# A change to a kernel

A Trainium2 kernel in Tile. Each change is traced through the code before it is run; then its result is given, and at the end why.

## The inputs

From the reference program:

~~~python
D_MODEL = 1024
BATCH = 1
SEQ = 512
DEPTH = 2
GRID_W = 64
CTX_LEN = 256
EPS = 1e-6
ROPE_THETA = 10000.0
F32 = jnp.float32
A_HEADS = 4
A_QK_DIM = 64
A_V_DIM = 2 * A_QK_DIM
A_WIDTH = A_HEADS * A_V_DIM
A_PROJ = 2 * (A_HEADS * 2 * A_QK_DIM) + A_WIDTH
Q_BLOCK = 128
B_HEADS = 8
B_HEAD = 64
B_WIDTH = B_HEADS * B_HEAD
B_DECAY_LORA = 64
B_AAA_LORA = 64
B_GATE_LORA = 128
B_GN_EPS = 64e-5
B_PROJ = 3 * B_WIDTH + B_DECAY_LORA + B_AAA_LORA + B_GATE_LORA
C_HEADS = 8
C_HEAD = 64
C_WIDTH = C_HEADS * C_HEAD
C_GROUPS = 2
C_REP = C_HEADS // C_GROUPS
C_STATE = 128
C_CONV = 5
C_CHUNK = 128
C_CONV_DIM = C_WIDTH + 2 * C_GROUPS * C_STATE
C_PROJ = C_WIDTH + C_CONV_DIM + 2 * C_HEADS
D_HEADS = 4
D_KEY = 64
D_VAL = 128
D_WIDTH = D_HEADS * D_VAL
D_GATE_LORA = 16
D_GATE_TAU = 16.0
D_CHUNK = 64
D_PROJ = 2 * D_HEADS * D_KEY + 2 * D_WIDTH + D_GATE_LORA
MLP_HIDDEN = 4 * D_MODEL
EVEN_IN = A_PROJ + B_PROJ
ODD_IN = C_PROJ + D_PROJ
MIX_WIDTH = A_WIDTH + B_WIDTH
def setup_inputs(seed=0):
    out = dict(first_inputs(seed))
    for name, value in second_inputs(seed + 1).items():
        if name != "x":
            out[name + "_2"] = value
    return out
def setup_inputs(seed=0):
    import zlib
    import numpy as np
    out = dict(_drawn_inputs(seed))
    spreads = {}
    factors = {'l0_norm1': 3.143,
     'l0_lam_q1': 5.303,
     'l0_lam_q2': 64.0,
     'l0_lam_k2': 4.719,
     'l0_subln': 4.041,
     'l0_w2_f': 8.0,
     'l0_w2_b': 8.0,
     'l0_a0': 8.0,
     'l0_k_k': 3.154,
     'l0_k_a': 3.374,
     'l0_lnx_w': 6.487,
     'l0_lnx_b': 24.279,
     'l1_conv_b': 7.195,
     'l1_d_skip': 200.0,
     'l1_ssm_norm': 16.884,
     'l1_gk_b_f': 8.0,
     'l1_gk_b_b': 8.0,
     'l1_gla_norm': 25.55,
     'b_gate_2': 24.375,
     'conv_b_2': 7.882,
     'l0_norm2': 2.887,
     'l1_norm2': 4.316,
     'l1_dt_bias_f': 21.744,
     'l1_a_log_b': 30.248,
     'l1_a_log_f': 8.0,
     'l1_dt_bias_b': 8.0}
    for name, (base, spread) in spreads.items():
        noise = np.random.default_rng([zlib.crc32(name.encode()), seed]).standard_normal(out[name].shape)
        drawn = base * np.exp(spread * noise) if base else spread * noise
        out[name] = __import__('jax').numpy.asarray(drawn.astype(out[name].dtype))
    for name, factor in factors.items():
        out[name] = (out[name] * factor).astype(out[name].dtype)
    return out
~~~

## The kernel

This version passes the check below. Parts that the changes do not touch are left out, as marked.

~~~python
import math
from contextlib import ExitStack
import numpy as np
import concourse.bacc as bacc
import concourse.bass as bass
import concourse.tile as tile
from concourse import mybir
from concourse.bass_utils import run_bass_kernel_spmd
F32 = mybir.dt.float32
F32R = mybir.dt.float32r
AF = mybir.ActivationFunctionType
ALU = mybir.AluOpType
AX = mybir.AxisListType
PSUM = bass.MemoryType.PSUM
ADD, SUB, MUL, MAX, MIN = ALU.add, ALU.subtract, ALU.mult, ALU.max, ALU.min
P = 128
D = 1024
NL, NC_, NT = 512, 256, 768
CTX, LAT = slice(0, 256), slice(256, 768)
K8 = [(k, k) for k in range(8)]
def _cols(v):
# ... lines 22 to 25 left out
    return np.ascontiguousarray(out.reshape(n, P).T)
# ... lines 27 to 33 left out
def _tT(x):
    n, d = x.shape
    return np.ascontiguousarray(x.T.reshape(d // P, P, n).transpose(1, 0, 2))
# ... lines 37 to 40 left out
def _vec_items(i):
    it = [("c2", np.stack([_cols(i["c_ctx"]), _cols(i["c"])], -1).reshape(P, 16))]
    for l in (0, 1):
        for n in ("mod_b", "norm1", "norm2"):
            it.append((f"{n}{l}", _cols(i[f"l{l}_{n}"])))
    for n in ("w0_f", "w0_b", "a0", "k_k", "k_a", "r_k", "lnx_w", "lnx_b", "mu", "subln"):
        it.append((n, _cols(i["l0_" + n])))
    it.append(("conv_w", np.concatenate([_cols(i["l1_conv_w"][k]) for k in range(5)], 1)))
    it.append(("conv_b", _cols(i["l1_conv_b"])))
    it.append(("dt_b", _cols(np.concatenate([i["l1_dt_bias_f"], i["l1_dt_bias_b"]]))))
    it.append(("a_log", np.tile(np.concatenate([i["l1_a_log_f"], i["l1_a_log_b"]]).reshape(1, 16), (P, 1))))
    it.append(("d_skip", _cols(np.repeat(i["l1_d_skip"], 64))))
    for n in ("ssm_norm", "gk_b_f", "gk_b_b", "gla_norm"):
        it.append((n, _cols(i["l1_" + n])))
    for l in range(2):
        for n in ("norm1", "norm2", "b_gate", "conv_b"):
            it.append((f"{n}2{l}", _cols(i[n + "_2"][l])))
        it.append((f"conv_w2{l}", np.concatenate([_cols(i["conv_w_2"][l][k]) for k in range(3)], 1)))
    it.append(("norm_f", _cols(i["norm_f_2"])))
    it.append(("fnorm", _cols(i["final_norm"])))
    it.append(("lam", np.concatenate([_cols(i["l0_lam_" + n]) for n in ("q1", "k1", "q2", "k2")], 1)))
    return it
def layout(i):
# ... lines 64 to 69 left out
    A = {"cv": np.ascontiguousarray(np.concatenate([a for _, a in items], 1))}
# ... lines 71 to 101 left out
def consts():
    C = {"ident": np.eye(P, dtype=np.float32)}
# ... lines 104 to 113 left out
    sg = np.where((np.arange(64) % 32) < 16, -1.0, 1.0).astype(np.float32)[:, None]
    C["rcos"] = np.tile(np.cos(ang).astype(np.float32), (2, 1))
    C["rsin"] = np.tile((np.sin(ang) * sg).astype(np.float32), (2, 1))
    a = np.arange(64)
    lo = (a[:, None] > a[None, :]).astype(np.float32)
    blk = lambda b: (a[:, None] // b == a[None, :] // b).astype(np.float32)
    levels = (blk(4), blk(16) - blk(4), 1.0 - blk(16))
    two = lambda m: np.tile(m, (2, 1))
    diag = lambda m: np.kron(np.eye(2, dtype=np.float32), m)
    mk = [two(np.eye(64, dtype=np.float32))]
    for d in range(2):
        L = lo if d == 0 else lo.T
        i = np.eye(64, dtype=np.float32)
        mk += [two(L.T + i), two(L.T), two(L.T + i), two(L.T * blk(4))]
        mk += [diag(L * m) for m in levels[1:]]
    C["mk"] = np.concatenate(mk, 1)
    C["hsum"] = (np.arange(P)[:, None] // 64 == np.arange(P)[None, :] // 64).astype(np.float32)
    sm = np.ones((P, NT), np.float32)
    sm[:, 0::64] = 0.0
    C["scm"] = sm
    lv = [two(2.0 * np.eye(64, dtype=np.float32))]
    for s in (32, 16, 8, 4, 2, 1):
        m = blk(2 * s) * ((a[:, None] // s) % 2 == 0) * ((a[None, :] // s) % 2 == 1)
        lv.append(two(m + m.T))
    C["lev"] = np.concatenate(lv, 1)
    p = np.arange(P)
    tri = (p[:, None] <= p[None, :]).astype(np.float32)
    C["tri"] = np.concatenate([tri, tri.T], 1)
    C["neg"] = np.concatenate([(1.0 - tri) * -1e30, (1.0 - tri.T) * -1e30], 1)
# ... lines 143 to 194 left out
class Plan:
# ... lines 196 to 202 left out
        self.end = 0.0
        for n, e in (("tensor", "pe"), ("vector", "dve"), ("scalar", "act"), ("gpsimd", "pool"), ("sync", "sp")):
            setattr(self, n, Lane(getattr(nc, n), e, self))
    def places(self, x):
# ... lines 207 to 210 left out
        if name not in self.mem:
# ... lines 212 to 214 left out
            if len(ring) >= b:
                old = self.mem[ring[-b]]
                m[None] = max([old[None]] + [max(v[0], v[2]) for k, v in old.items() if k is not None])
# ... lines 218 to 221 left out
        lo = hi = x.offset % pitch if pitch > 1 else x.offset
# ... lines 223 to 229 left out
        meet = [v for k, v in m.items() if k is not None and k[0] <= hi and lo <= k[1] and k[2] < key[3] and p < k[3]]
# ... lines 231 to 264 left out
    def load_after(self, behind, dst, src):
        r = self.scalar.dma_start(dst, src)
        if behind is not None:
# ... lines 268 to 270 left out
    def note(self, e, op, a, k):
        args = list(a) + [v for v in k.values()]
        aps = [x for x in args if hasattr(x, "ap") and hasattr(x, "tensor")]
        outs = [aps[0]] + ([k["accum_out"]] if k.get("accum_out") is not None else [])
        t = self.at[e]
        lat = lambda src: (SAME[src] if src == eng else TO_PE[src] if eng == "pe" else DELAY[src])
# ... lines 277 to 279 left out
        for x in aps:
            r = self.places(x)
            if r is None:
                continue
            meet, own = r
            w = any(x is o for o in outs)
# ... lines 286 to 322 left out
    def run(self, *streams):
        live = [Stream(*g, 0.0) if isinstance(g, tuple) else Stream(g, 0, 0.0) for g in streams]
        while live:
            now = self.at["pe"]
            can = []
            for s in live:
                if s.live or s.rest:
                    continue
                if s.cond is not None:
# ... lines 332 to 340 left out
            if r is self:
                live.remove(s)
                p = s.parent
                if p is not None:
# ... lines 345 to 355 left out
    def start(p, live, at):
        while p.rest and p.live < p.depth:
            live.append(Stream(p.rest.pop(0), p.prio, at, p))
# ... lines 359 to 383 left out
    for _ in g:
# ... lines 385 to 392 left out
class Kern:
    def __init__(self, tc, A, out):
        self.tc, self.nc, self.A, self.out = tc, Plan(tc), A, out
# ... lines 396 to 408 left out
    def _load(self):
        while len(self.raws) < 2 and self.todo:
            n, i = self.todo.pop(0)
            src = self.A[n][i]
# ... lines 413 to 440 left out
    def gemm(self, w, x, kts, pieces, f=0, first=True, last=True):
# ... lines 442 to 444 left out
        mm = self.nc.tensor.matmul
# ... lines 446 to 460 left out
    def bank(self):
        return self.pg.tile([P, 512], F32, tag="g", name=self.nm("g"), bufs=self.gb)
# ... lines 463 to 466 left out
    def small(self, shape, tag, bufs=2, dt=F32):
        return self.kp.tile(shape, dt, tag=tag, name=self.nm(tag), bufs=bufs)
    def build(self):
        nc, tc, A = self.nc, self.tc, self.A
# ... lines 471 to 518 left out
    def setup(self):
# ... lines 520 to 524 left out
        self.ident = self.cp.tile([P, P], F32, name="ident")
# ... lines 526 to 532 left out
        self.cs = self.cp.tile([P, 8, 2], F32, name="c2s")
# ... lines 534 to 539 left out
        ps = self.pmod.tile([P, 512], F32, tag="mod", name=self.nm("pmod"), bufs=1)
# ... lines 541 to 555 left out
        ps = self.pmod.tile([P, 512], F32, tag="mod", name=self.nm("pmodT"), bufs=1)
# ... lines 557 to 596 left out
    def gains(self, l, sc, g):
# ... lines 598 to 600 left out
        nc.vector.tensor_tensor(gain, gain, g.unsqueeze(2).to_broadcast([P, 8, 2]), op=MUL)
        return gain
    def new_ss(self, n=NL, tag="ssk"):
        t = lambda a, w: self.xp.tile([P, w], F32, name=self.nm(a), tag=a, bufs=1)[:, :n]
        return [t("ssk", NT)] + ([t("ssk7", NL)] if n == NL else []) if tag == "ssk" else [t(tag, NL)]
# ... lines 606 to 616 left out
    def rstd(self, ss, scale, eps, bank=None, r=None):
        nc = self.nc
        n = ss[0].shape[1]
        r = self.tmp(n) if r is None else r
        nc.log_table()
        for a in range(0, n, 512):
            b = min(n, a + 512)
            ps = (bank or self.bank)()
# ... lines 625 to 628 left out
    def ada(self, X, H, ss, l, sh, gain, parts, cols):
# ... lines 630 to 634 left out
        def scaled(k):
            t = self.tmp(n)
            nc.vector.tensor_tensor(t, X(k), rstd, op=MUL)
            return t
        nxt = scaled(0)
        for k in range(8):
# ... lines 641 to 643 left out
            for sl, j in parts:
                nc.scalar.activation(H(0, k, sl), t[:, sl], AF.Identity, bias=mod[:, sh + k, j : j + 1], scale=gain[:, k, j : j + 1])
                nc.gpsimd.tensor_scalar(u[:, sl], t[:, sl], gain[:, k, j : j + 1], mod[:, sh + k, j : j + 1], op0=MUL, op1=ADD)
            nc.vector.tensor_tensor(H(1, k, a), u, H(0, k, a).bitcast(F32), op=SUB)
# ... lines 648 to 659 left out
    def layer0(self):
        nc, tc, A = self.nc, self.tc, self.A
        pool = lambda st, n, b=1, **k: st.enter_context(tc.tile_pool(name=n, bufs=b, **k))
        mod = self.mods[0]
        with ExitStack() as es:
            self.ntmp = 6
            X = [self.slot("X") for _ in range(2)]
            for k in range(2):
                nc.sync.dma_start(X[k][:, :, CTX], A["cT"][:, 4 * k : 4 * k + 4, :])
                nc.sync.dma_start(X[k][:, :, LAT], A["xT"][:, 4 * k : 4 * k + 4, :])
# ... lines 670 to 672 left out
            with ExitStack() as pa:
                s1 = pool(pa, "s0b", 1)
                self.kp = pool(pa, "k0")
                Xk = lambda k: X[k // 4][:, k % 4, :]
                mw = [self.slot("mw", a=1)[:, 0, :2048].rearrange("p (a b) -> p a b", a=8) for _ in range(3)]
# ... lines 678 to 681 left out
                H = [[self.slot("H", F32R, s1 if i + k == 2 else None) for k in range(2)] for i in range(2)]
# ... lines 683 to 685 left out
                def col(s, evac, ahead=True):
                    w = self.strip("win0", s, ahead)
                    pl, pc = self.bank(), self.bank()
                    for j, _ in enumerate(self.gemm(w, xx, K8, [(pl, LAT), (pc[:, :256], CTX)])):
# ... lines 690 to 697 left out
                with self.psum(4), tc.tile_pool(name="pm0", bufs=1, space=PSUM) as self.pm:
                    one = lambda: self.pm.tile([P, 512], F32, tag="m1", name=self.nm("m1"), bufs=4)
                    rw, cols, prep = self.rwkv_cols(col, done)
                    sel = self.small([P, 2], "msel", 1)
                    sel4 = self.ident.rearrange("p (a b) -> p a b", b=32)[:, :, 0:2]
# ... lines 703 to 709 left out
                    def vectors(k):
                        ps = one()
                        nc.vector.memset(ps[:, :256], 0.0)
                        for n in range(8):
                            o = 32 * (n % 4)
                            nc.tensor.matmul(ps[o : o + 2, :256], self.cs[:, n, :], mw[k % 3][:, n, :], start=n < 4, stop=n >= 4, tile_position=(0, o))
# ... lines 716 to 722 left out
                        nc.vector.tensor_tensor(mod[:, k : k + 9 : 8, :], ps[:, :4].rearrange("p (a b) -> p a b", a=2), self.cvs("mod_b0")[:, k : k + 9 : 8].unsqueeze(2).to_broadcast([P, 2, 2]), op=ADD)
                        nc.vector.tensor_scalar(gain[:, k, :], mod[:, 8 + k, :], 1.0, self.cvs("norm10", k, k + 1), op0=ADD, op1=MUL)
                    vectors(0)
                    rstd = self.rstd(ss, 1.0 / D, self.eps6, bank=one)
                    for k in range(8):
# ... lines 728 to 732 left out
                        nc.vector.tensor_tensor(H[1][k // 4][:, k % 4, :], u, H[0][k // 4][:, k % 4, :].bitcast(F32), op=SUB)
# ... lines 734 to 741 left out
                    self.consts(self.sg2, ("mk",), last)
# ... lines 743 to 745 left out
            with tc.tile_pool(name="pm1", bufs=1, space=PSUM) as self.pm, tc.tile_pool(name="pmodE", bufs=1, space=PSUM) as self.pmod, tc.tile_pool(name="k0s", bufs=1) as self.kp:
                self.ntmp, self.pace = 4, 1525
                mods = chain(*[self.mod(0, r) for r in (1, 2)])
                def paced():
                    for n, _ in enumerate(mods):
# ... lines 751 to 754 left out
            with self.psum(7), tc.tile_pool(name="k0p", bufs=1) as self.kp:
                self.ntmp = 8
                self.X = [self.slot("X") for _ in range(2)]
                for k in range(2):
                    nc.sync.dma_start(self.X[k][:, :, CTX], A["cT"][:, 4 * k : 4 * k + 4, :])
                    nc.sync.dma_start(self.X[k][:, :, LAT], A["xT"][:, 4 * k : 4 * k + 4, :])
                parts = [(LAT, 1), (CTX, 0)]
                self.run((self.wout(0, 0, oa, parts, NT, pool=self.kp), FILL), self.rwkv_post(rw))
                ob = rw["y"]
        self.open_xp()
        with self.psum(7), tc.tile_pool(name="pmodT", bufs=1, space=PSUM) as self.pmod, tc.tile_pool(name="k0t", bufs=1) as self.kp:
            self.ntmp = 6
            self.tail(0, 1, ob, parts, NT, aside=self.mods_aside(1))
            for k in range(2):
                nc.scalar.dma_start(self.xd[:, 4 * k : 4 * k + 4, :], self.X[k][:, :, LAT])
    def attn_cols(self, col, late, done):
        nc = self.nc
        q, kk, v = self.slot("q"), self.slot("k"), self.slot("v", a=6)
# ... lines 773 to 782 left out
        nc.vector.scalar_tensor_tensor(self.nlam, ex[:, 1:2], -lam_init, ex[:, 0:1], op0=ADD, op1=SUB)
        def evac_qk(f, pl, pc):
            dst = (q if f < 4 else kk)[:, f % 4, :]
            nc.vector.tensor_copy(dst[:, CTX], pc)
            raw = self.tmp(512)
            nc.scalar.copy(raw, pl)
            def finish():
# ... lines 790 to 794 left out
                nc.gpsimd.tensor_tensor(dst[:, LAT], raw, t, op=ADD)
# ... lines 796 to 806 left out
        return (q, kk, v), gen
    def natural(self, src, dst, one):
        nc = self.nc
        for a, b in ((0, 4), (4, 6)):
            ps = one()
            for t in range(a, b):
                nc.tensor.transpose(ps[:, (t - a) * P : (t - a + 1) * P], src[:, t * P : (t + 1) * P], self.ident)
            (nc.scalar.copy if a == 0 else nc.vector.tensor_copy)(dst(a, b), ps[:, : (b - a) * P].rearrange("p (a b) -> p a b", b=P))
    def attn0(self, qkv, one):
        nc = self.nc
        q, kk, v = qkv
        J = [slice(0, 64), slice(64, 128)]
        t0, seg = self.nc.at["pe"], [0]
        def pace():
            seg[0] += 1
# ... lines 822 to 828 stand in the diff
                nc.vector.tensor_tensor(ql[J[m], :], q[J[m], h, qs], Q[J[m], m, :].bitcast(F32), op=SUB)
            for m in range(2):
                nc.scalar.copy(Q[J[1 - m], m, :], ql[J[m], :])
            yield pace()
            nk = 256 if qb < 2 else 768
            e = [self.tmp(768) for _ in range(2)]
            for a in range(0, nk, 512):
                b = min(nk, a + 512)
# ... lines 837 to 845 stand in the diff
            nc.vector.tensor_scalar(mx, mx, -0.125, None, op0=MUL)
            yield pace()
            for m in range(2):
                nc.scalar.activation(e[m][:, :nk], e[m][:, :nk], AF.Exp, bias=mx[:, m : m + 1], scale=0.125, accum_out=r[:, m : m + 1])
            yield pace()
            nc.vector.reciprocal(r, r)
            nc.vector.tensor_tensor(r[:, 1:], r[:, 1:], self.nlam, op=MUL)
            yield pace()
            nc.gpsimd.tensor_scalar(e[1][:, :nk], e[1][:, :nk], r[:, 1:], 0.0, op0=MUL, op1=ADD)
            yield pace()
            nc.vector.scalar_tensor_tensor(e[0][:, :nk], e[0][:, :nk], r[:, 0:1], e[1][:, :nk], op0=MUL, op1=ADD)
            yield pace()
            wt = e[1]
            for a in range(0, nk, 512):
                b = min(nk, a + 512)
                pt = one()
# ... lines 862 to 871 stand in the diff
        def norm(h):
            nc.scalar.activation(kk[:, h, :], q[:, h, :], AF.Square)
            yield pace()
            for a in (0, 512):
                b = min(NT, a + 512)
                ps = one()
                nc.tensor.matmul(ps[:, : b - a], self.ones, kk[:, h, a:b], start=True, stop=True)
                nc.scalar.activation(kk[:, h, a:b], ps[:, : b - a], AF.Ln, bias=self.eps5, scale=1.0 / 128)
                yield pace()
            nc.scalar.activation(kk[:, h, :], kk[:, h, :], AF.Exp, scale=-0.5)
# ... lines 882 to 895 stand in the diff
    def rwkv_cols(self, col, done):
        nc = self.nc
        lora = lambda *a: self.lora(*a, bank=lambda: self.pm.tile([P, 512], F32, tag="m1", name=self.nm("m1"), bufs=4))
        cum = []
        wd = self.kp.tile([P, NT], F32, name="wd")
        sg = self.sg2.tile([P, NT], F32, name="sg")
        lw = self.lw = self.kp.tile([P, 1024], F32, name="lora0")
        om = self.kp.tile([P, 14], F32, name="om")
        hm = self.kp.tile([P, 14], F32, name="hm")
        nc.vector.tensor_scalar(om, self.cvs("mu"), -1.0, 1.0, op0=MUL, op1=ADD)
# ... lines 906 to 911 left out
        self.bvd = self.dp.tile([P, 4, NT], F32, name="bvd")
        got = {}
        def evac(f, pl, pc):
            f -= 12
            if f < 12:
                dst = got[f] = self.small([P, NT], "rkv"[f // 4], 2)
            else:
                dst = wd if f == 12 else sg
# ... lines 920 to 925 left out
            nc.scalar.mul(dst[:, CTX], pc, om[:, f : f + 1])
            nc.scalar.mul(dst[:, LAT], pl, om[:, f : f + 1])
# ... lines 928 to 930 left out
            nc.vector.scalar_tensor_tensor(dst, t, hm[:, f : f + 1], dst, op0=MUL, op1=ADD)
# ... lines 932 to 939 left out
        def head(h):
            hs = slice(h * P, (h + 1) * P)
            kx, kk, b = got[4 + h], self.small([P, NT], "kk", 2), self.small([P, NT], "bb", 2)
            sq = self.tmp()
            nc.scalar.activation(sq, kx, AF.Square, scale=self.cvs("k_k", h, h + 1))
            lora(self.hsum, sq, lambda ps, t: nc.scalar.activation(kk[:, t], ps, AF.Sqrt))
            yield
            nc.vector.tensor_scalar(kk, kk, 1e-12, None, op0=MAX)
            nc.vector.reciprocal(kk, kk)
            nc.vector.scalar_tensor_tensor(kk, kx, self.cvs("k_k", h, h + 1), kk, op0=MUL, op1=MUL)
# ... lines 950 to 953 left out
            nc.gpsimd.tensor_tensor(b, kk, a, op=MUL)
# ... lines 955 to 974 left out
            for n, t in enumerate((r, kx, v, kk, b)):
# ... lines 976 to 978 left out
    def lora(self, w, x, fn, bank=None):
        for t in (slice(0, 512), slice(512, 768)):
            ps = (bank or self.bank)()[:, : t.stop - t.start]
            self.nc.tensor.matmul(ps, w, x[:, t], start=True, stop=True)
            fn(ps, t)
    def rwkv_steps(self, rw, extra, qkv):
        nc = self.nc
        cum = rw["cum"]
        C0 = 0.5 * math.exp(-0.5)
        mm = nc.tensor.matmul
        J = [slice(0, 64), slice(64, 128)]
# ... lines 990 to 998 stand in the diff
            for j in range(2):
                nc.gpsimd.memset(dp[d][j], 1.0)
        room = [self.slot("room", a=1)[:, 0, :] for _ in range(3)]
        ARs = {}
        for n, x in enumerate(dg):
            t = self.wp.tile([P, 1024], F32, tag=("whi", "wlo")[n % 2], name=self.nm("AR"), bufs=2)
            nc.gpsimd.memset(t, 0.0)
            ARs[x] = [t[:, a : a + 512].rearrange("p (a b) -> p a b", a=2) for a in (0, 512)]
        nc.gpsimd.memset(room[0], 0.0)
        LTs, Ws, KDs, ins = {}, {}, {}, {}
        for n, x in enumerate(dg):
            t = [room[0][:, 768 * n + a : 768 * n + a + 256].rearrange("p (a b) -> p a b", a=2) for a in (0, 256, 512)]
            LTs[x], Ws[x] = t[:2], t[2]
            KDs[x] = [room[1][:, 512 * n + a : 512 * n + a + 256].rearrange("p (a b c) -> p a b c", a=2, b=2) for a in (0, 256)]
            ins[x] = room[2][:, 640 * n : 640 * n + 640].rearrange("p (n h i) -> p n h i", n=5, h=2)
        self.modrows = room[1][:, 2048:2560]
        bank = lambda: self.pm.tile([P, 512], F32, tag="m1", name=self.nm("m1"), bufs=7)
        ps1 = lambda: bank()[:, :128].rearrange("p (a b) -> p a b", a=2)
        HJ = [(h, j) for h in range(2) for j in range(2)]
# ... lines 1018 to 1028 stand in the diff
        order = [list(range(12)), [3, 2, 1, 0] + list(range(11, 3, -1))]
        S = {}
        seen, parts = {}, {}
        ended = {}
        def ct(d, g, tag, shape, bufs=1):
            return self.kp.tile([P] + shape, F32, tag=f"{tag}{d}{g}", name=self.nm(tag), bufs=bufs)
        def load(i, d, g):
            nc.scalar.dma_start(ins[d, g], self.rkv[order[d][i], g].rearrange("p n (h i) -> p n h i", h=2))
        def local(i, d, g):
            c = order[d][i]
            cs = slice(c * 64, c * 64 + 64)
            hs = slice(2 * g, 2 * g + 2)
            r, kx, v, kk, b = (ins[d, g][:, n, :, :] for n in range(5))
            Dp = dp[d][i % 2][:, hs, :]
            Din, Dex = (Dp[:, :, 1:65], Dp[:, :, 0:64]) if d == 0 else (Dp[:, :, 0:64], Dp[:, :, 1:65])
            Dc = Dp[:, :, 64:65] if d == 0 else Dp[:, :, 0:1]
            nc.scalar.activation(Din, cum[d][:, hs, cs], AF.Exp, scale=-C0)
            Di = ct(d, g, "X", [2, 64], 2)
            nc.scalar.activation(Di, cum[d][:, hs, cs], AF.Exp, scale=C0)
            AR, BK = ARs[d, g][i % 2], ct(d, g, "BK", [2, 128])
            LT, W = LTs[d, g][i % 2], Ws[d, g]
            for j in range(2):
                nc.vector.tensor_tensor(AR[J[j], :, 64 + 64 * j : 128 + 64 * j], kk[J[j]], Dex[J[j]], op=MUL)
                nc.gpsimd.tensor_tensor(AR[J[j], :, 192 * j : 192 * j + 64], r[J[j]], Din[J[j]], op=MUL)
            for j in range(2):
                nc.vector.tensor_tensor(BK[J[j], :, J[j]], b[J[j]], Di[J[j]], op=MUL)
# ... lines 1055 to 1081 stand in the diff
                nc.vector.tensor_tensor(X, I2, ps, op=SUB)
                if it == 0:
                    if i < 11:
                        load(i + 1, d, g)
                    for j in range(2):
                        nc.scalar.copy(LT[J[j], :, J[j]], G[J[j], :, j, A[j]])
# ... lines 1088 to 1095 stand in the diff
                ps = ps1()
                both(ps, LT, X)
# ... lines 1098 to 1105 stand in the diff
                    DT = XT
                yield
                for it in range(3):
                    ps = ps1()
                    both(ps, W, XT)
                    if it == 2 and l == 2:
                        for j in range(2):
                            nc.vector.tensor_tensor(LT[J[j], :, J[j]], DT[J[j]], ps[J[j]], op=SUB)
# ... lines 1114 to 1143 stand in the diff
                nc.scalar.mul(UV[J[j], :, j, :], ps[J[j]], -1.0)
            yield
            if i < 11:
                ps = ps1()
                pairs(ps, lambda h, j: KD[:, h, j, :], lambda h, j: UV[:, h, j, :])
                Sn = ct(d, g, "S", [2, 64], 2)
                if s0 is None:
                    nc.vector.tensor_tensor(Sn, ps, Dc.to_broadcast([P, 2, 64]), op=MUL)
                else:
                    nc.vector.tensor_tensor(Sn, s0, ps, op=ADD)
                    nc.vector.tensor_tensor(Sn, Sn, Dc.to_broadcast([P, 2, 64]), op=MUL)
# ... lines 1155 to 1164 stand in the diff
                nc.scalar.copy(cum[d][:, hs, cs], ps)
                seen[c, g] = d
            ended[d, g] = i + 1
            yield
        def locals_(d, g):
            load(0, d, g)
            for i in range(12):
                yield Wait(lambda: ended.get((d, g), 0) >= i - 1)
                yield from local(i, d, g)
        def states(d, g):
            for i in range(12):
                yield Wait(lambda: (i, d, g) in parts)
                yield from state(i, d, g)
        self.run((extra, 0), (self.attn0(qkv, bank), 0), *[(states(*x), 1) for x in dg], *[(locals_(*x), 2) for x in dg])
# ... lines 1179 to 1202 left out
        yield Par([part(h) for h in range(4)], 4)
    def grow(self, l, f, g, pp, parts):
        x = self.X[f // 4][:, f % 4, :]
        for (ps, t), (_, j) in zip(pp, parts):
            self.nc.vector.scalar_tensor_tensor(x[:, t], ps, self.mods[l][:, g + f, j : j + 1], x[:, t], op0=MUL, op1=ADD)
    def banks(self, parts):
        return [(self.bank()[:, : t.stop - t.start], t) for t, _ in parts]
    def wout(self, l, half, o, parts, nt, then=None, pool=None):
# ... lines 1211 to 1213 left out
        for h in range(4):
            nc.scalar.copy(hi[:, h, :], o[:, h, :])
            nc.vector.tensor_tensor(lo[:, h, :], o[:, h, :], hi[:, h, :].bitcast(F32), op=SUB)
        oo = (lambda k, t: hi[:, k, t], lambda k, t: lo[:, k, t])
        for g in range(4):
            w = self.strip(f"wout{l}", 4 * half + g)
            for f in range(2):
                pp = self.banks(parts)
                yield from self.gemm(w, oo, K8[:4], pp, f)
                self.grow(l, 2 * g + f, 16, pp, parts)
# ... lines 1224 to 1226 left out
    def tail(self, l, half, ob, parts, nt, done=None, aside=iter(())):
        nc = self.nc
        Xk = lambda k: self.X[k // 4][:, k % 4, :]
# ... lines 1230 to 1235 left out
        drain(self.wout(l, half, ob, parts, nt, then))
        H = [[self.slot("H", F32R)[:, :, :nt] for _ in range(2)] for _ in range(2)]
# ... lines 1238 to 1240 left out
        def up(f, ahead=True):
            w = self.strip(f"w1{l}", f, ahead)
            pp = self.banks(parts)
# ... lines 1244 to 1251 left out
            nc.vector.tensor_tensor(lo, t, hi.bitcast(F32), op=SUB)
            hid[f] = (hi, lo)
        def down(j):
            hx = tuple((lambda k, t, s=s: hid[4 * j + k][s][:, t]) for s in range(2))
            for g in range(4):
                w = self.strip(f"w2{l}", 4 * j + g)
                for f in range(2):
                    pp = self.banks(parts)
                    yield from self.gemm(w, hx, [(k, k) for k in range(4)], pp, f)
                    self.grow(l, 2 * g + f, 40, pp, parts)
                    if j == 7:
                        if done is None:
# ... lines 1264 to 1266 left out
        self.ada(Xk, Hk, ss, l, 24, gain, parts, [up(f, False) for f in range(2)])
# ... lines 1268 to 1274 left out
        if done is None:
            self.ss = ss
    def layer1(self):
        nc, tc, A = self.nc, self.tc, self.A
        pool = lambda st, n, b=1, **k: st.enter_context(tc.tile_pool(name=n, bufs=b, **k))
        with ExitStack() as es:
# ... lines 1281 to 1290 left out
            u, up = pr[:, :NT], pr[:, NT : NT + 512]
# ... lines 1292 to 1294 left out
            Xk = lambda k: self.X[k // 4][:, k % 4, :]
            H = [[self.slot("H", F32R) for _ in range(2)] for i in range(2)]
# ... lines 1297 to 1299 left out
            def col(s, evac, ctx=True, ahead=True, bank=None):
                w = self.strip("win1", s, ahead)
                bank = bank or self.bank
                pp = [(bank(), LAT)] + ([(bank()[:, :256], CTX)] if ctx else [])
                g = self.gemm(w, xx, K8, pp)
                yield from g
                evac(*[p for p, _ in pp])
# ... lines 1307 to 1309 left out
            natural = lambda src, dst: self.natural(src, dst, one)
# ... lines 1311 to 1313 left out
            kT = pg.tile([P, 2, NT], F32, name="kT")
# ... lines 1315 to 1330 left out
            self.ada(Xk, Hk, self.ss, 1, 0, self.gains(1, 8, self.cvs("norm11")), [(CTX, 0), (LAT, 1)], [col(0, evac_dg, ahead=False), col(1, evac_k(0), ahead=False, bank=one)])
# ... lines 1332 to 1341 left out
            def evac_conv(f):
                def ev(pl, pc=None):
                    p = self.tmp(776)
                    o = 0 if pc is not None else 260
                    if pc is not None:
# ... lines 1347 to 1356 left out
                    if f < 4:
                        dst = self.tmp()
                    elif f < 6:
                        dst = bT[:, f - 4, :]
# ... lines 1361 to 1363 left out
                    nc.vector.scalar_tensor_tensor(dst[:, LAT], p[:, 260:772], 1.0, a[:, 260:772], op0=ADD, op1=MUL)
                    nc.vector.scalar_tensor_tensor(dst[:, CTX], p[:, 0:256], 1.0, a[:, 0:256], op0=ADD, op1=MUL)
                    if f < 4:
                        nc.scalar.mul(ys[:, f, :], dst[:, LAT], self.cvs("d_skip", f, f + 1))
                        late.append(lambda: natural(dst, lambda a, b: xn[:, a:b, f * P : (f + 1) * P]))
                    else:
                        late.append(lambda: natural(dst, lambda a, b: bn[:, a:b, (f - 4) * P : (f - 3) * P]))
                return ev
            gate = {}
            def evac_silu(n, f):
                def ev(pl):
                    if n not in gate:
                        gate[n] = self.slot(n)[:, :, :NL]
                    dst = gate[n][:, f, :]
                    t = self.tmp(NL)
                    nc.scalar.activation(t, pl, AF.Tanh, scale=0.5)
                    nc.scalar.mul(dst, pl, 0.5)
                    nc.vector.scalar_tensor_tensor(dst, t, 1.0, dst, op0=ADD, op1=MUL)
# ... lines 1382 to 1429 left out
    def ssd_prep(self, u, one):
        nc = self.nc
        T = lambda n: self.kp.tile([P, 6, 16], F32, name=n)
        ps = one()[:, :96].rearrange("p (a b) -> p a b", b=16)
# ... lines 1434 to 1458 left out
        ps = one()
# ... lines 1460 to 1475 left out
    def ssd_mix(self, pool, xn, bT, bn, cT, ys, one, there):
        nc = self.nc
        small = lambda shape, tag, bufs: pool.tile(shape, F32, tag=tag, name=self.nm(tag), bufs=bufs)
# ... lines 1479 to 1488 left out
        def unit(d, g):
            hT = None
            order = [0, 1, 2, 3, 4, 5] if d == 0 else [1, 0, 5, 4, 3, 2]
            for n, c in enumerate(order):
                hs = slice(8 * d + 4 * g, 8 * d + 4 * g + 4)
                if c >= 2:
                    i0 = (c - 2) * P
                    R = one()
# ... lines 1497 to 1499 left out
                    E = small([P, 4, P], "E", 2)
# ... lines 1501 to 1503 left out
                    G = small([P, 4, P], "G", 2)
# ... lines 1505 to 1567 left out
    def gla_levels(self, pool, qT, kT, vn, cum, yg, one):
        nc = self.nc
        small = lambda shape, tag, bufs: pool.tile(shape, F32, tag=tag, name=self.nm(tag), bufs=bufs)
# ... lines 1571 to 1582 left out
        def at(x, flip=0):
# ... lines 1584 to 1622 left out
        yield Par([base(t) for t in range(2)], 2)
        yield Par(lv, 3)
        for cp in range(2):
            cs = slice(64 * cp, 64 * cp + 64)
# ... lines 1627 to 1638 left out
    def gla_carry(self, pool, qT, kT, vn, cum, yg, one):
        nc = self.nc
        small = lambda shape, tag, bufs: pool.tile(shape, F32, tag=tag, name=self.nm(tag), bufs=bufs)
        TAU = 1.0 / 16
        def carry(d):
            S = None
            order = [0, 1, 2, 3, 4, 5] if d == 0 else [1, 0, 5, 4, 3, 2]
            for n, c in enumerate(order):
                cs = slice(c * P, (c + 1) * P)
# ... lines 1648 to 1696 left out
        ps = [one() for _ in range(2)]
# ... lines 1698 to 1764 left out
        ps = self.bank()
# ... lines 1766 to 1768 left out
        nc.vector.tensor_tensor(t, t, ps, op=MUL)
# ... lines 1770 to 1776 left out
    def block2(self, l):
        nc, tc, A = self.nc, self.tc, self.A
# ... lines 1779 to 1781 left out
        with ExitStack() as es:
# ... lines 1783 to 1788 left out
            H = self.H
# ... lines 1790 to 1815 left out
            def to(dst, d):
# ... lines 1817 to 1823 left out
            J = [slice(0, 64), slice(64, 128)]
            qd = lambda p, j: ot[:, 2 + p + 4 * j, :]
            ql = lambda p: H(16 + p)
# ... lines 1827 to 1845 left out
            def evac_v(dst, p, d, key):
                def ev(ps):
                    t = self.tmp(NL)
                    nc.vector.tensor_tensor(to(t, d), nat(ps, d), nat(rs[0], d), op=MUL)
                    def fin():
                        pt = one()
# ... lines 1852 to 1884 left out
            def dil_unit(p, g, j, half, mx, dn, OV):
# ... lines 1886 to 1906 left out
                s0, s1 = sets[0][0], sets[-1][0] + 1
# ... lines 1908 to 1912 left out
                pt = one()
# ... lines 1914 to 1925 left out
            def dil(p):
                parts = []
# ... lines 1928 to 2049 left out
        with ExitStack() as es:
# ... lines 2051 to 2053 left out
            X = kp.tile([P, 8, NL], F32, name="X2")
            for k in range(8):
                nc.gpsimd.dma_start(X[:, k, :], self.xd[:, k, :])
            mm = (lambda k, t: mg(k)[:, t], lambda k, t: mg(8 + k)[:, t])
            for f in range(8):
                w = self.strip(f"wo2{l}", f)
                ps = self.bank()
                drain(self.gemm(w, mm, K8, [(ps, ALL)]))
                nc.vector.scalar_tensor_tensor(X[:, f, :], ps, 0.5, X[:, f, :], op0=MUL, op1=ADD)
                self.norm_step(f, X[:, f, :], self.cvs(f"norm22{l}", f, f + 1))
            H = self.H
# ... lines 2065 to 2092 left out
            for f in range(8):
                ps = self.bank()
                for n, (nm, j, k0, nk) in enumerate(((f"wda2{l}", 2 * f, 0, 8), (f"wda2{l}", 2 * f + 1, 8, 8), (f"wdb2{l}", f, 16, 6))):
                    w = self.strip(nm, j)
                    drain(self.gemm(w, hx, [(k, k0 + k) for k in range(nk)], [(ps, ALL)], 0, n == 0, n == 2))
# ... lines 2098 to 2112 left out
def kernel(**inputs):
    host = layout(inputs)
    nc = bacc.Bacc("TRN2", target_bir_lowering=False, num_devices=1)
    arrays, A = {}, {}
    for name, a in host.items():
        arrays[f"in_{name}_dram"] = a
        A[name] = nc.dram_tensor(f"in_{name}_dram", a.shape, mybir.dt.from_np(a.dtype), kind="ExternalInput").ap()
# ... lines 2120 to 2125 left out
~~~

## The check

Each version is built for the chip and then run in the instruction-level simulator with its race detector on. The run must end, and the outputs must be finite and agree with the reference within bounds. A version can fail by a data race, a semaphore race, a deadlock, NaN or inf, wrong values, a read of memory that it has not written, or a refusal by the build. The simulator fills memory that was never written with NaN and refuses most reads of bytes that still belong to an earlier tile. Tile gives a tile its slot at its first write; tiles of one tag take their slots in the order in which the code first writes them, while other ready work may be reordered; a deadlock over slots is found when the kernel is built.

## Change 1, to the kernel above

~~~diff
--- before.py
+++ after.py
@@ -822,7 +822,7 @@
             return Until(t0 + self.pace * seg[0])
         def unit(h, qb, K, KL):
             qs = slice(qb * P, (qb + 1) * P)
-            Q, ql = self.small([P, 2, P], "aq", 3, F32R), self.small([P, P], "aql", 2)
+            Q, ql = self.small([P, 2, P], "aq", 2, F32R), self.small([P, P], "aql", 2)
             for m in range(2):
                 nc.scalar.copy(Q[J[m], m, :], q[J[m], h, qs])
             for m in range(2):
@@ -837,9 +837,9 @@
                 for m in range(2):
                     ps = one()
                     nc.tensor.matmul(ps[:, : b - a], Q[:, m, :], K[:, m, a:b], start=True, stop=False)
-                    nc.tensor.matmul(ps[:, : b - a], Q[J[m], m, :], KL[J[m], a:b], start=False, stop=True)
+                    nc.tensor.matmul(ps[:, : b - a], Q[:, m, :], KL[:, m, a:b], start=False, stop=True)
                     nc.scalar.copy(e[m][:, a:b], ps[:, : b - a])
-                    yield pace()
+                yield pace()
             mx, r = self.small([P, 2], "mx", 3), self.small([P, 2], "rs", 3)
             for m in range(2):
                 nc.vector.reduce_max(mx[:, m : m + 1], e[m][:, :nk], axis=AX.X)
@@ -862,10 +862,12 @@
                 for k in range(a, b, P):
                     nc.tensor.transpose(pt[:, k - a : k - a + P], e[0][:, k : k + P], self.ident)
                 nc.scalar.copy(wt[:, a:b], pt[:, : b - a])
-                yield pace()
+            yield pace()
             pd = one()[:, :P]
             for k in range(nk // P):
-                nc.tensor.matmul(pd, v[:, k, h * P : (h + 1) * P], wt[:, k * P : (k + 1) * P], start=k == 0, stop=k == nk // P - 1)
+                for c in range(2):
+                    o = h * P + 64 * c
+                    nc.tensor.matmul(pd[J[c], :], v[:, k, o : o + 64], wt[:, k * P : (k + 1) * P], start=k == 0, stop=k == nk // P - 1)
             nc.scalar.copy(q[:, h, qs], pd)
             yield pace()
         nc.log_table()
@@ -882,14 +884,16 @@
             yield pace()
             nc.vector.scalar_tensor_tensor(q[:, h, :], q[:, h, :], self.subln, kk[:, h, :], op0=MUL, op1=MUL)
             yield pace()
+        K, KL = self.small([P, 2, NT], "ak", 1, F32R), self.small([P, 2, NT], "akl", 1, F32R)
+        for m in range(2):
+            nc.gpsimd.memset(KL[J[1 - m], m, :].bitcast(F32), 0.0)
         for h in range(4):
-            K, KL = self.small([P, 2, NT], "ak", 1, F32R), self.small([P, NT], "akl", 1, F32R)
             for m in range(2):
                 nc.scalar.copy(K[J[m], m, :], kk[J[m], h, :])
             yield pace()
             for m in range(2):
                 nc.scalar.copy(K[J[1 - m], m, :], kk[J[m], h, :])
-                nc.vector.tensor_tensor(KL[J[m], :], kk[J[m], h, :], K[J[m], m, :].bitcast(F32), op=SUB)
+                nc.vector.tensor_tensor(KL[J[m], m, :], kk[J[m], h, :], K[J[m], m, :].bitcast(F32), op=SUB)
             yield pace()
             yield Par([unit(h, qb, K, KL) for qb in range(6)], 2)
             yield from norm(h)
@@ -990,9 +994,13 @@
         two = lambda m: m.unsqueeze(1).to_broadcast([P, 2, m.shape[1]])
         I = self.mk[:, :64]
         mk = lambda d, a, w: self.mk[:, 64 + 512 * d + a : 64 + 512 * d + a + w]
-        mG = [[two(mk(d, 64 * j, 128)) for j in range(2)] for d in range(2)]
+        def windows(x):
+            (p, w), *_ = x.ap
+            return bass.AP(tensor=x.tensor, offset=x.offset, ap=[[p, w], [0, 2], [64, 2], [1, 128]])
+        mG = [windows(mk(d, 0, 128)) for d in range(2)]
         mN = [two(mk(d, 192, 64)) for d in range(2)]
         mW = [[None] + [mk(d, 128 + 128 * l, 128).rearrange("p (a b) -> p a b", a=2).unsqueeze(1).to_broadcast([P, 2, 2, 64]) for l in (1, 2)] for d in range(2)]
+        E = [self.ident[:, j] for j in J]
         dg = [(d, g) for g in range(2) for d in range(2)]
         dp = [[self.kp.tile([P, 4, 65], F32, name=f"dp{d}{j}") for j in range(2)] for d in range(2)]
         for d in range(2):
@@ -1018,11 +1026,9 @@
         def pairs(dst, lhs, rhs, start=True, stop=True):
             for h, j in HJ:
                 mm(dst[J[j], h, :], lhs(h, j), rhs(h, j), start=start, stop=stop)
-        def turn(dst, src, j, to):
-            if to == 0:
-                nc.tensor.transpose(dst, src, I[J[j]])
-            else:
-                mm(dst, src, I[J[j]], start=True, stop=True)
+        def turn(dst, src, flip=0):
+            for h, j in HJ:
+                mm(dst[J[j ^ flip], h, :], src[:, h, :], E[j], start=True, stop=True)
         def both(dst, lhs, rhs, **k):
             for h, j in HJ:
                 mm(dst[J[j], h, :], lhs[:, h, J[j]], rhs[:, h, :], start=True, stop=True)
@@ -1055,27 +1061,25 @@
                 nc.gpsimd.tensor_tensor(BK[J[j], :, J[1 - j]], kx[J[j]], Di[J[j]], op=MUL)
             UV = ct(d, g, "UV", [2, 2, 64], 2)
             ps = ps1()
+            turn(ps, v, 1)
+            for j in range(2):
+                nc.gpsimd.memset(UV[J[j], :, j, :], 0.0)
+                nc.scalar.copy(UV[J[1 - j], :, j, :], ps[J[1 - j]])
+            yield
+            G = ct(d, g, "G", [2, 2, 128], 2)
+            gp = bank().rearrange("p (a b) -> p a b", a=2)
             for h, j in HJ:
-                turn(ps[J[1 - j], h, :], v[J[j], h, :], j, 1 - j)
-            for j in range(2):
-                nc.scalar.copy(UV[J[1 - j], :, j, :], ps[J[1 - j]])
-            yield
-            G = ct(d, g, "G", [2, 2, 128], 2)
-            gp = [bank()[:, :256].rearrange("p (a b) -> p a b", a=2) for _ in range(2)]
-            for h, j in HJ:
-                mm(gp[j][:, h, :], BK[:, h, :], AR[:, h, 128 * j : 128 * j + 128], start=True, stop=True)
+                mm(gp[J[j], h, :], BK[:, h, J[j]], AR[:, h, :], start=True, stop=True)
             A = [slice(64, 128), slice(0, 64)]
             for j in range(2):
-                nc.vector.tensor_tensor(W[J[j], :, J[j]], gp[j][J[j], :, A[j]], mN[d][J[j]], op=MUL)
-            for j in range(2):
-                nc.vector.tensor_tensor(G[:, :, j, :], gp[j], mG[d][j], op=MUL)
+                nc.vector.tensor_tensor(W[J[j], :, J[j]], gp[J[j], :, 64 + 64 * j : 128 + 64 * j], mN[d][J[j]], op=MUL)
+            nc.vector.tensor_tensor(G, gp.rearrange("p a (b c) -> p a b c", b=2), mG[d], op=MUL)
             yield
             I2 = two(I)
             for it in range(3):
                 ps = ps1()
                 if it == 0:
-                    for h, j in HJ:
-                        turn(ps[J[j], h, :], W[J[j], h, J[j]], j, j)
+                    both(ps, W, I2)
                 else:
                     both(ps, W, X)
                 X = ct(d, g, "X", [2, 64], 2)
@@ -1088,8 +1092,8 @@
                 elif it == 1:
                     KD = KDs[d, g][i % 2]
                     ps = bank()[:, :256]
-                    for h in range(2):
-                        nc.tensor.transpose(ps[:, h * P : (h + 1) * P], BK[:, h, :], self.ident)
+                    for h, j in HJ:
+                        mm(ps[J[j], h * P : (h + 1) * P], BK[:, h, J[j]], self.ident, start=True, stop=True)
                     nc.scalar.copy(KD.rearrange("p a b c -> p (a b c)"), ps)
                 yield
             for l in (1, 2):
@@ -1098,8 +1102,7 @@
                 nc.vector.tensor_tensor(W.rearrange("p a (b c) -> p a b c", b=2), ps.unsqueeze(2).to_broadcast([P, 2, 2, 64]), mW[d][l], op=MUL)
                 if l == 1:
                     pt = ps1()
-                    for h, j in HJ:
-                        turn(pt[J[j], h, :], X[J[j], h, :], j, j)
+                    turn(pt, X)
                     XT = DT = ct(d, g, "XT", [2, 64], 3)
                     nc.scalar.copy(DT, pt)
                 else:
@@ -1114,30 +1117,27 @@
                     else:
                         XT = ct(d, g, "XT", [2, 64], 3)
                         nc.vector.tensor_tensor(XT, DT, ps, op=SUB)
-                    if l == 1 and it == 0:
-                        R0 = ct(d, g, "R0", [2, 64], 2)
-                        p2 = ps1()
-                        pairs(p2, lambda h, j: G[J[1 - j], h, j, A[j]], lambda h, j: UV[J[1 - j], h, j, :])
-                        nc.scalar.copy(R0, p2)
                     yield
                 if l == 1:
                     pt = ps1()
-                    for h, j in HJ:
-                        turn(pt[J[j], h, :], XT[J[j], h, :], j, j)
+                    turn(pt, XT)
                     X = ct(d, g, "X", [2, 64], 2)
                     nc.scalar.copy(X, pt)
                     yield
-            parts[i, d, g] = (c, cs, Dc, AR, G, UV, KD, R0, LT)
+            parts[i, d, g] = (c, cs, Dc, AR, G, UV, KD, LT)
         def state(i, d, g):
-            c, cs, Dc, AR, G, UV, KD, R0, T = parts.pop((i, d, g))
+            c, cs, Dc, AR, G, UV, KD, T = parts.pop((i, d, g))
             hs = slice(2 * g, 2 * g + 2)
             s0 = S.get((d, g))
-            R = R0
-            if s0 is not None:
-                ps = ps1()
-                both(ps, AR[:, :, 64:192], s0)
-                nc.vector.tensor_tensor(R, R0, ps, op=ADD)
-                yield
+            ps = ps1()
+            for h in range(2):
+                for j in range(2):
+                    mm(ps[J[j], h, :], G[:, h, j, 64 * (1 - j) : 64 * (1 - j) + 64], UV[:, h, j, :], start=True, stop=s0 is None)
+                for j in range(2 if s0 is not None else 0):
+                    mm(ps[J[j], h, :], AR[:, h, 64 + 64 * j : 128 + 64 * j], s0[:, h, :], start=False, stop=True)
+            R = ct(d, g, "R", [2, 64])
+            nc.scalar.copy(R, ps)
+            yield
             ps = ps1()
             both(ps, T, R)
             for j in range(2):
@@ -1155,10 +1155,11 @@
                 S[d, g] = Sn
                 yield
             ps = ps1()
-            for h, j in HJ:
-                if s0 is not None:
+            for h in range(2):
+                for j in range(2 if s0 is not None else 0):
                     mm(ps[J[j], h, :], s0[:, h, :], AR[:, h, 192 * j : 192 * j + 64], start=True, stop=False)
-                mm(ps[J[j], h, :], UV[:, h, j, :], G[:, h, j, 64 * j : 64 * j + 64], start=s0 is None, stop=True)
+                for j in range(2):
+                    mm(ps[J[j], h, :], UV[:, h, j, :], G[:, h, j, 64 * j : 64 * j + 64], start=s0 is None, stop=True)
             if (c, g) in seen:
                 nc.vector.tensor_tensor(cum[0][:, hs, cs], cum[seen[c, g]][:, hs, cs], ps, op=ADD)
             else:
~~~

### Trace

1. Hunks in order.
 - `aq` ring goes from 3 to 2.
 - The score correction uses the full `Q[:, m, :]` against a new three-axis `KL`. Two `yield pace()` lines move out one level.
 - `pd` is built in two 64-column halves.
 - `K`/`KL` are allocated once before the head loop, `KL` as `[P, 2, NT]` with a zeroed half.
 - `mG` becomes a hand-made overlapping AP, and `E` is new.
 - `turn` is rewritten as a whole-K matmul.
 - `UV` gets a zero memset, `gp` becomes one full bank, and `G` is one instruction.
 - `KD` is built by matmul against `ident`.
 - `R0` is removed. `R` (tag `R`, one buffer) is built in `state`, and the output loop is regrouped.

2. Does `Q` with two slots suffice? `Par([unit(h, qb, K, KL) for qb in range(6)], 2)` runs two units at once, and each unit takes one `Q`. `start` adds a stream only while `p.live < p.depth`, so unit 2 writes its `Q` after unit 0 or unit 1 has emitted all its readers. `aql` already had two slots under the same pattern. No slot waits on code emitted later.

3. Is the score sum right? `Q[J[m], m]` is the rounded q, and `Q[J[1-m], m]` is its remainder. `KL[J[m], m]` is the remainder of k, and `KL[J[1-m], m]` must be zero. For m=0 the memset covers partitions 64–127 of plane 0; for m=1 it covers 0–63 of plane 1. The later writes go to `KL[J[m], m, :]`, which is disjoint from both. The product is q_hi·k_lo over 64 rows, as before, and no byte of `KL` is unwritten. The zeros survive all four heads.

4. Can head 1 overwrite `K` under head 0's matmuls? The tile is now shared rather than reallocated. Head 1's copies are emitted after the `Par` (the scheduler skips a stream with `s.live or s.rest`), and Tile orders these writes after earlier readers. The memset writes through `.bitcast(F32)` into an F32R tile; zero has the same bits either way. Whether a builder check objects to that producer is not shown by any line.

5. `pd`: k=0,c=0 starts on partitions 0–63, and k=0,c=1 starts on 64–127. Does the second start clear the first half's bits? The Trainium skill's PSUM page gives the zero region as the bank × the 32-partition quadrants written, so c=1 touches quadrants 2 and 3 only. Then k=1..5 (or k=1 when `nk` is 256) accumulate each half. `vectors` already keeps several started quadrants of one bank open at once. Output column `o = h*P + 64*c` lands on `J[c]`, the same order as the old single matmul. With `yield pace()` moved out, each `ps` or `pt` is still written and copied within its own trip, so no bank is held across the yield.

6. `mG`: `windows(mk(d, 0, 128))` gives `[[p,128],[0,2],[64,2],[1,128]]`. For j=1 it reads offsets 64..191 of the direction's 512 columns, which equals the old `mk(d, 64, 128)`. Column order is L.T+i, L.T, L.T+i, so j=0 gets (L.T+i, L.T) and j=1 gets (L.T, L.T+i), as before. It is a read within one partition row, partition step from dim 0. Legal.

7. `gp`: each h takes 256 floats, so two h fill 512 = 2 KiB, one bank exactly. `mm(gp[J[j], h, :], BK[:, h, J[j]], AR[:, h, :])` writes 64×256, and four of these fill the bank. The old `gp[j][.., A[j]]` was column 64:128 of block 0 or 0:64 of block 1, that is 64:128 and 128:192 of the whole row; the new `64 + 64 * j` gives the same. `G` then reads one PSUM input of shape [128,2,2,128] with an SBUF mask, within VectorE's limit of one PSUM tensor input.

8. `turn`: out[m,n] = Σ src[p,h,m]·ident[p,64j+n] = src[64j+n,h,m], a transpose of half j. With `flip=1`, half 0 of `v` lands on partitions 64–127, as the old `ps[J[1 - j]]`. `X`, `XT` and `v` are written on all 128 partitions, so zero weights do not meet NaN. `both(ps, W, I2)` relies on zero off-diagonal blocks in `W`: `room[0]` is memset once, later writes to the whole of `W` are multiplied by `mW`, built with `diag`, so those blocks stay zero. `KD` by `ident[128,128]` yields BK columns J[j] as rows, equal to the removed transpose.

9. `UV` now enters R with full K. `memset(UV[J[j], :, j, :], 0.0)` plus the copy to `UV[J[1 - j], :, j, :]` cover every element. Could a stale half remain when `state` reads it? The overwrite `nc.scalar.mul(UV[J[j], :, j, :], ps[J[j]], -1.0)` is emitted after the R matmuls in the same `state`, so R sees zeros. The slot for chunk i repeats that of i-2; `locals_` waits for `ended >= i - 1`, which is state i-2 finished.

10. R's accumulation, i=0: `s0` is None, so every matmul has start and stop. i=5: h=0 starts on both halves, then two `AR` matmuls add, all on h=0; then h=1 starts, clearing bits for columns whose sums are complete. No data is cleared. `64 * (1 - j)` equals the old `A[j]`, and `AR[:, h, 64+64j:128+64j]` equals the old `both` slice. The output loop follows the same pattern: h=0 closes before h=1 starts. i=11 skips the `Sn` block, and the output still uses `s0`.

11. Names and space: `R0` leaves `parts` on both sides, eight items packed and unpacked. `A` and `I` remain defined for their remaining users. `KL` adds 3072 B, `aq` drops 1024 B, `R0` drops 4·2·512 = 4096 B, and `R` adds 4·512 = 2048 B: the net is 0 B, all in `self.kp`. `R` with one slot is read by `both(ps, T, R)` before the next state's copy is emitted, so its release does not depend on later work.

12. Weighing: the arithmetic reproduces the old values, and every widened contraction meets written zeros. The riskiest new access is the full-K read of `UV` in `state`; the `memset(UV[J[j], :, j, :], 0.0)` line closes it. The one residue is a possible builder objection to the bitcast memset of `KL`. The forecast is a pass.

Verdict before the run: it passes the check (chance of passing: 89 in 100).

### Result

The version passed the check.

## Why change 1 passed

A near version was refused by the build:

~~~text
AssertionError: memset: ap has dtype dt.float32r, which MEMSET cannot write (the compiler back end fails NEFF generation with NCC_IXCG864, an ISA check); memset a float32 bitcast of the access pattern instead, ap.bitcast(dt.float32), which fills it with the constant's float32 bits (a float32r matmul truncates the low 12 mantissa bits of whatever the tile holds)
  line 1176, in rwkv_steps: self.run((extra, 0), (self.attn0(qkv, bank), 0), *[(states(*x), 1) for x in dg], *[(locals_(*x), 2) for x in dg])
  line 339, in run: r = next(s.gen, self)
  line 889, in attn0: nc.gpsimd.memset(KL[J[1 - m], m, :], 0.0)
  line 189, in call: r = f(*a, **k)
~~~

From that version to this one (the hunks that bear on the fault; 5 others are left out):

~~~diff
--- before.py
+++ after.py
@@ -887,5 +887,5 @@
         K, KL = self.small([P, 2, NT], "ak", 1, F32R), self.small([P, 2, NT], "akl", 1, F32R)
         for m in range(2):
-            nc.gpsimd.memset(KL[J[1 - m], m, :], 0.0)
+            nc.gpsimd.memset(KL[J[1 - m], m, :].bitcast(F32), 0.0)
         for h in range(4):
             for m in range(2):
~~~

The widest new risk is the score correction, which now contracts all 128 partitions: `Q[:, m, :]` against `KL[:, m, a:b]`. Only `KL[J[m], m, :]` carries a remainder of k; the other half must hold zero, or `Q`'s remainder half adds a spurious product.

The line `nc.gpsimd.memset(KL[J[1 - m], m, :].bitcast(F32), 0.0)` writes that half once before the head loop. Later writes go only to `KL[J[m], m, :]`, so the zeros hold for all four heads.

The near version wrote `nc.gpsimd.memset(KL[J[1 - m], m, :], 0.0)` and was refused at that line: `ap has dtype dt.float32r, which MEMSET cannot write`. The tile is F32R, so the memset needs the float32 view of the same bytes. This rule comes from the message. The message adds that a float32r matmul truncates the low 12 mantissa bits; for 0.0 those bits are zero, so nothing is lost.

`UV` meets the same need in the full-K sum for `R`, and `memset(UV[J[j], :, j, :], 0.0)` meets it; that tile is plain F32 and needs no bitcast.

On a chip. No chip run of this version is shown, and a pass in the simulator leaves that open.

The trace in hindsight. The forecast was right. Steps 3 and 9 decided it: the score correction and the sum for `R` each read halves that a new memset zeroes before the first read. Recounted: space 3072 − 1024 − 4096 + 2048 = 0 B; `gp` 2 × 256 floats = 2 KiB; mask columns 4 × 64 + 2 × 128 = 512. Step 4 left open whether a builder check objects to the bitcast memset. The result settles that it is accepted, and the near run shows that the form without the bitcast is refused.

To carry over. When a matmul is widened to the full contraction over a half-used F32R tile, check that the idle half is zeroed before its first read and that its memset goes through a float32 bitcast.
